# A change to a kernel

A Trainium2 kernel in Tile. Each change is traced through the code before it is run; then its result is given, and at the end why.

## The inputs

From the reference program:

~~~python
D_MODEL = 1024
BATCH = 1
SEQ = 256
DEPTH = 2
GRID_W = 64
CTX_LEN = 256
D_MIX = 1024
HEAD_DIM = 64
EPS = 1e-6
A_GROUPS = 4
A_WIDTH = A_GROUPS * HEAD_DIM
CHUNK = 128
B_HEADS = 8
B_KV_HEADS = 2
B_GROUP = B_HEADS // B_KV_HEADS
B_WIDTH = B_HEADS * HEAD_DIM
B_KV_WIDTH = B_KV_HEADS * HEAD_DIM
Q_BLOCK = 128
ATTN_SCALE = HEAD_DIM ** -0.5
ROPE_THETA = 10000.0
HALF_ROT = HEAD_DIM // 2
ROPE_FREQS = HALF_ROT // 2
C_HEADS = 4
C_WIDTH = C_HEADS * HEAD_DIM
M_CHUNK = 128
F_BIAS_LO = 3.0
F_BIAS_HI = 6.0
SPLIT_SIZES = (A_WIDTH, A_WIDTH, A_WIDTH,
               B_WIDTH, B_KV_WIDTH, B_KV_WIDTH, B_WIDTH,
               C_WIDTH, C_WIDTH, C_WIDTH, C_WIDTH, C_WIDTH, 4 * C_HEADS)
D_IN = 3 * A_WIDTH + 2 * B_WIDTH + 2 * B_KV_WIDTH + 5 * C_WIDTH + 4 * C_HEADS
N_MIXERS = 2
N_A_LAYERS = (DEPTH + 1) // 2
N_B_LAYERS = DEPTH // 2
ATTN_SCALE_2 = HEAD_DIM ** -0.5
A_DILATED = ((128, 1), (512, 4), (2048, 16))
A_N_GROUPS = 3
B_HEADS_2 = D_MODEL // HEAD_DIM
def setup_inputs(seed=0):
    out = dict(first_inputs(seed))
    for name, value in second_inputs(seed + 1).items():
        if name != "x":
            out[name + "_2"] = value
    return out
def setup_inputs(seed=0):
    import zlib
    import numpy as np
    out = dict(_drawn_inputs(seed))
    spreads = {}
    factors = {'b_ada': 4.506,
     'g_norm': 5.502,
     'b_s': 8.0,
     'g_q': 8.0,
     'g_k': 8.0,
     'g_head': 8.0,
     'norm_mix_2': 8.0,
     'norm_ffn_2': 4.813,
     'rel_bias_2': 4.696,
     'a_q_norm_2': 8.0,
     'a_k_norm_2': 8.0,
     'b_f_bias_2': 8.0,
     'b_q_norm_2': 8.0,
     'b_k_norm_2': 8.0,
     'router_group_b_2': 7.751,
     'router_expert_b_2': 8.0}
    for name, (base, spread) in spreads.items():
        noise = np.random.default_rng([zlib.crc32(name.encode()), seed]).standard_normal(out[name].shape)
        drawn = base * np.exp(spread * noise) if base else spread * noise
        out[name] = __import__('jax').numpy.asarray(drawn.astype(out[name].dtype))
    for name, factor in factors.items():
        out[name] = (out[name] * factor).astype(out[name].dtype)
    return out
~~~

## The kernel

This version passes the check below. Parts that the changes do not touch are left out, as marked.

~~~python
import math
from collections import deque
from contextlib import ExitStack
import numpy as np
import concourse.bass as bass
import concourse.tile as tile
from concourse import mybir
F32 = mybir.dt.float32
F16 = mybir.dt.float16
BF16 = mybir.dt.bfloat16
I32 = mybir.dt.int32
AF = mybir.ActivationFunctionType
OP = mybir.AluOpType
# ... lines 14 to 16 left out
WS = 256.0
# ... lines 18 to 105 left out
    at = [(g * 3 + k) * D + hf * 512 for hf in range(2) for g in range(3) for k in range(3)]
    w["a_w_in"] = np.stack([blocks(wa[:, c:c + 512]) for c in at])
    at = [k * D + hf * 512 for hf in range(2) for k in range(3)]
# ... lines 109 to 149 left out
    o, at = {}, 0
# ... lines 151 to 154 left out
class Stage:
    nw2, nw1, nh1, nk4, nraw = 6, 5, 6, 4, 4
    def __init__(self, ctx, tc, ap, coff, poff, loff):
# ... lines 158 to 160 left out
        self.rp = ctx.enter_context(tc.tile_pool(name="raw", bufs=1))
        self.wp = ctx.enter_context(tc.tile_pool(name="wts", bufs=1))
        self.dp = ctx.enter_context(tc.tile_pool(name="dr", bufs=1, space=bass.MemoryType.DRAM))
        self.wk = ctx.enter_context(tc.tile_pool(name="wk", bufs=1))
        self.sm = ctx.enter_context(tc.tile_pool(name="sm", bufs=1))
        self.mp = ctx.enter_context(tc.tile_pool(name="main", bufs=1))
        self.psb = {"mm": 2, "tr": 2, "s": 2, "o": 1, "ad": 1}
        self.pp = ctx.enter_context(tc.tile_pool(name="ps", bufs=1, space=PSUM))
# ... lines 169 to 176 left out
    def ps(self, tag, dt=F32):
        return self.pp.tile([128, 512], dt, name="ps_" + tag, tag=tag, bufs=self.psb[tag])
    def raw(self):
        return self.rp.tile([128, 4, 512], F32, name="raw", tag="raw", bufs=self.nraw)
    def big(self, dt=F32, shape=(8, 256)):
        return self.mp.tile([128, *shape], dt, name="big", tag="big", bufs=2)
    def qk(self, dt=F16, shape=(4, 4, 256)):
        return self.mp.tile([128, *shape], dt, name="qk", tag="qk", bufs=2)
# ... lines 185 to 190 left out
    def szb(self):
        return self.mp.tile([128, 512], F32, name="szb", tag="szb", bufs=2)
    def w2(self, n, shape=(512,)):
        return self._w(n, "w2", 512, shape, F32, self.nw2)
    def w1(self, n, shape=(256,)):
        return self._w(n, "w1", 256, shape, F32, self.nw1)
# ... lines 197 to 199 left out
        return self.wk.tile([128, D], F32, name=n, tag="k4", bufs=self.nk4)
    def k4h(self, n):
        return self.wk.tile([128, 2, D], F16, name=n, tag="k4", bufs=self.nk4)
# ... lines 203 to 208 left out
    def small(self, n, w, bufs=2):
# ... lines 210 to 220 left out
    def act(self, out, in_, func, **kw):
        return self.nc.scalar.activation(out, in_, func, **kw)
# ... lines 223 to 228 left out
    def stt(self, out, a, s, b, op0, op1):
        return self.nc.vector.scalar_tensor_tensor(out, a, s, b, op0=op0, op1=op1)
# ... lines 231 to 237 left out
        p = self.ps("mm").rearrange("p (a n) -> p a n", a=4)
# ... lines 239 to 257 left out
    def hilo(self, hi, lo, src, scale=1.0):
        self.act(hi, src, AF.Copy, scale=scale)
        if isinstance(scale, float) and scale == 1.0:
            self.tt(lo, src, hi, OP.subtract)
        else:
            self.stt(lo, src, scale, hi, OP.mult, OP.subtract)
# ... lines 264 to 267 left out
    def lane(self, name, gens, depth=2):
        if name not in self.lanes:
            self.lanes[name] = (deque(), deque(), depth)
            self.turn.append(name)
# ... lines 272 to 278 left out
    def step(self, force=False):
        for _ in range(len(self.turn)):
# ... lines 281 to 283 left out
            while len(act) < depth and wait:
                act.append(wait.popleft())
            if act and (force or act[0][1] <= self.clock):
                e = act.popleft()
                if self.advance(e):
                    act.append(e)
# ... lines 290 to 311 left out
    def after(self, g):
        self.posts.append([g, self.clock])
    def settle(self, force=False):
        old, self.posts = self.posts, []
        keep = []
        for e in old:
            if not (force or e[1] <= self.clock) or self.advance(e):
                keep.append(e)
# ... lines 320 to 327 left out
    def setup(self):
# ... lines 329 to 338 left out
        cs = self.w1("cs")[:, :24].rearrange("p (c k) -> p c k", c=3)
        o, _ = self.poff["c1"]
        src = self.params[:, o:o + 24].rearrange("p (c k) -> p c k", c=3)
        self.act(cs, src, AF.Tanh, scale=0.5)
        self.stt(cs, cs, 1.0, src, OP.add, OP.mult)
# ... lines 344 to 356 left out
    def wtile(self, tag, shape=(4, 512), dt=F16):
        return self.wp.tile([128, *shape], dt, name=tag, tag=tag, bufs=4)
    def fetch(self, src, halves=range(2)):
        raws = []
        for hf in halves:
# ... lines 362 to 364 left out
            raws.append(raw.rearrange("p (k n) -> p k n", k=4))
        return raws
    def split_w(self, wh, wl, raw, on=None):
        self.act(wh, raw, AF.Copy, scale=WS)
        (on or self.nc.vector).scalar_tensor_tensor(wl, raw, WS, wh, op0=OP.mult, op1=OP.subtract)
    def conv_steps(self, raws, halves, n=2):
        for raw in raws:
            wh, wl = self.wtile("wh"), self.wtile("wl")
            halves.append((wh, wl))
            N = raw.shape[2]
            for k in range(0, 4, n):
                self.split_w(wh[:, k:k + n, :N], wl[:, k:k + n, :N], raw[:, k:k + n])
                yield
    def conv(self, raws, n=2):
        halves = []
        for _ in self.conv_steps(raws, halves, n):
            pass
        return halves
    def load_w(self, src):
        halves, raws = [], self.fetch(src)
        self.convq.append((halves, self.conv_steps(raws, halves)))
        return halves
    def need(self, w):
        while any(h is w for h, _ in self.convq):
# ... lines 389 to 395 left out
    def proj_k(self, o, x, T, w, n0, n1, k, start, stop):
        xh, xl = x
        t = slice(T * 128, T * 128 + 128)
        wh, wl = w[k // 4]
        self.mm(o, xh[:, k, t], wh[:, k % 4, n0:n1], start, False)
        self.mm(o, xh[:, k, t], wl[:, k % 4, n0:n1], False, False)
        self.mm(o, xl[:, k, t], wh[:, k % 4, n0:n1], False, stop)
    def proj(self, x, T, w, n0, n1, post, n=0, a=0, ks=range(8)):
        self.need(w)
        p = self.ps("mm")
# ... lines 406 to 437 left out
    def ada_feat(self, blk, l, v0, gname, res):
        w = self.ap["w_ada" if blk == 0 else "w_ada_2"][l]
        def done(p):
            sb = self.w2("adasb")
            self.act(sb, p, AF.Copy)
# ... lines 443 to 448 left out
            for r in range(2) if blk == 0 else (2,):
# ... lines 450 to 452 left out
                self.stt(a, m[:, 1], 1.0, self.P(f"{gname}_{l}"), OP.add, OP.mult)
                res.append((a, m[:, 0]))
        return self.ada(blk, [(w[:, v0 * D:(v0 + 2) * D], 4)], None, done)
    def ada_quarters(self, gname, res):
        w, z, n = self.ap["w_ada_0"], self.cz, D // 4
        for r in range(2):
            m = self.cp.tile([128, 2, 8], F32, name=f"mod000{r}")
            a = self.cp.tile([128, 8], F32, name=f"modA000{r}")
            res.append((a, m[:, 0], m[:, 1]))
        for h in range(4):
# ... lines 463 to 473 left out
            sb = self.w1("adasb")
            self.act(sb[:64], p[:64, :n], AF.Copy)
# ... lines 476 to 481 left out
            for r, (a, sh, sc) in reversed(list(enumerate(res))):
                self.tt(sc[:, c], qv[:, 1, :, r], bias[:, 1, c], OP.add)
                self.stt(a[:, c], sc[:, c], 1.0, self.P(f"{gname}_0")[:, c], OP.add, OP.mult)
                self.tt(sh[:, c], qv[:, 0, :, r], bias[:, 0, c], OP.add)
            yield
    def mod_pair(self, xs, T, mods, xT, h):
# ... lines 488 to 494 left out
        for k in range(2):
            kk, c = 2 * h + k, slice(256 * k, 256 * k + 256)
            if k:
                self.ts(v[:, c], p[:, c], A[:, kk:kk + 1], OP.mult, B[:, kk:kk + 1], OP.add)
            else:
                self.act(v[:, c], p[:, c], AF.Identity, scale=A[:, kk:kk + 1], bias=B[:, kk:kk + 1])
        vv = v.rearrange("p (k w) -> p k w", k=2)
        xh, xl = (t[:, 2 * h:2 * h + 2, T * 128:T * 128 + 256] for t in xT)
        self.act(xh, vv, AF.Copy)
        self.tt(xl, vv, xh, OP.subtract)
    def ada_gate(self, blk, parts, scales, res):
        nc = self.nc
        wn, bn = ("w_ada", "b_ada") if blk == 0 else ("w_ada_2", "b_ada_2")
        segs = [(self.ap[wn][l][:, v * D:(v + 1) * D], 2) for l, v in parts]
        def bias():
            brow = self.w2("brow")
            for i, (l, v) in enumerate(parts):
                for j in range(2):
                    q = 32 * (2 * i + j)
                    nc.sync.dma_start(brow[q:q + 1, :], self.ap[bn][l:l + 1, v * D + j * 512:v * D + j * 512 + 512])
            return brow
        def done(p):
            sb = self.w2("adasb")
            for i, (l, v) in enumerate(parts):
                self.act(sb[64 * i:64 * i + 64], p[64 * i:64 * i + 64], AF.Copy, scale=scales[i])
            for i, (l, v) in enumerate(parts):
                for r in range(2 if blk == 0 and l == 0 else 1):
                    scr = self.dp.tile([1, D], F32, name=f"gs{blk}{l}{v}{r}")
                    for j in range(2):
                        q = 32 * (2 * i + j) + r + 2 * blk
                        nc.sync.dma_start(scr[:, j * 512:(j + 1) * 512], sb[q:q + 1, :])
                    res[l, v, r] = scr
        return self.ada(blk, segs, bias, done)
    def gate_bc(self, scr, n, g=None):
        if g is None:
            g = self.w2("gate")
        self.nc.gpsimd.dma_start(g, bass.AP(tensor=scr.tensor, offset=scr.offset + n * 512, ap=[[0, 128], [1, 512]]))
        return g
    def rstd_row(self, x, out):
        sq = self._w("sq", "w2", D, (D,), BF16, self.nw2)
        ss = self.small("ss", 1, 4)
        self.act(sq, x, AF.Square, scale=1.0 / 32, accum_out=ss)
        self.rpow(out, ss, EPS)
    def square(self, T, n, x):
        if n == 0:
            self.ssq[T] = self.small("ssq", 2, 4)
        sq = self._w("sqh", "w1", 512, (512,), BF16, self.nw1)
        self.act(sq, x, AF.Square, scale=1.0 / 32, accum_out=self.ssq[T][:, n:n + 1])
    def rstd2(self, T, r=None):
        ss = self.ssq[T]
        if r is None:
            r = self.small("rs", 1, 4)
        s = self.small("ss", 1, 4)
        self.stt(s, ss[:, 0:1], EPS, ss[:, 1:2], OP.add, OP.add)
        self.rpow(r, s, None)
        return r
    def normed(self, T, x):
        r = self.rstd2(T)
        y = self.k4("xn")
        a = self.ts(y[:, 0:512], x[:, 0:512], r, OP.mult)
        b = self.act(y[:, 512:1024], x[:, 512:1024], AF.Copy, scale=r)
        self.tail = (a.ins, b.ins)
        return y
    def xhat(self, x, inplace=False):
        r = self.small("rs", 1, 4)
        self.rstd_row(x, r)
        y = x if inplace else self.k4("xn")
        self.ts(y, x, r, OP.mult)
        return y
    def mod_T(self, xn, mods, xT, T):
        A, B = mods
        c = slice(T * 128, T * 128 + 128)
        for k0 in (0, 4):
            p = self.ps("tr")
            half = xn[:, k0 * 128:k0 * 128 + 512]
            half = half.rearrange("p (k n) -> p k n" if isinstance(xT, tuple) else "p (n k) -> p k n", k=4)
            for k in range(4):
                self.tr(p[:, k * 128:(k + 1) * 128], half[:, k])
            if isinstance(xT, tuple):
                v = self.w2("nv")
                out = [v[:, k * 128:(k + 1) * 128] for k in range(4)]
            else:
                out = [xT[:, k0 + k, c] for k in range(4)]
# ... lines 578 to 584 stand in the diff
            if isinstance(xT, tuple):
                xh, xl = xT
                vv = v.rearrange("p (k w) -> p k w", k=4)
                self.nc.vector.tensor_copy(xh[:, k0:k0 + 4, c], vv)
                self.nc.gpsimd.tensor_tensor(xl[:, k0:k0 + 4, c], vv, xh[:, k0:k0 + 4, c], op=OP.subtract)
    def head_rstd(self, p, H, eps_scale, sq=None):
        if sq is None:
            sq = self.w2("hsq", (H, 64)) if H > 4 else self.w1("hsq", (H, 64))
        ss = self.small("hss", H, 3)
        self.act(sq.rearrange("p h d -> p (h d)"), p, AF.Square, scale=0.125)
        self.nc.vector.tensor_reduce(ss, sq, axis=AX.X, op=OP.add)
        r = self.small("hr", H, 3)
        self.rpow(r, ss, EPS * eps_scale)
        return r
    def head_scale(self, out, x, r, H):
        self.late_pool = self.nc.gpsimd.tensor_tensor(out, x, r, op=OP.mult).ins
    def resid(self, dst, p, gt, on=None):
        t = self.w2("rsd")
        self.tt(t, p, gt, OP.mult)
        (on or self.nc.vector).tensor_tensor(dst, dst, t, op=OP.add)
    def y_T(self, y, T, k0):
        n = y.shape[1] // 128
        q = self.ps("tr")
        for k in range(n):
            self.tr(q[:, k * 128:(k + 1) * 128], y[:, k * 128:(k + 1) * 128])
        c = slice(T * 128, T * 128 + 128)
        qq = q[:, :n * 128].rearrange("p (k t) -> p k t", k=n)
        self.hilo(self.yT[0][:, k0:k0 + n, c], self.yT[1][:, k0:k0 + n, c], qq, 1.0 / 16)
    def silu(self, out, p):
        self.act(out, p, AF.Tanh, scale=0.5 / WS)
        self.stt(out, out, 1.0, p, OP.add, OP.mult)
    def logsig(self, a, z, w, s):
        nc = self.nc
        self.act(z, a, AF.Abs)
        self.act(z, z, AF.Exp, scale=-1.0)
        self.ts(w, z, 2.0, OP.add)
        nc.vector.reciprocal(w, w)
        self.tt(z, z, w, OP.mult)
        self.tt(w, z, z, OP.mult)
        self.ts(s, w, 1.0 / 17, OP.mult, 1.0 / 15, OP.add)
        for k in (13, 11, 9, 7, 5, 3, 1):
            self.tt(s, s, w, OP.mult)
            self.ts(s, s, 1.0 / k, OP.add)
        self.tt(s, s, z, OP.mult)
        self.ts(a, a, 0.0, OP.min)
        self.stt(a, s, -2.0, a, OP.mult, OP.add)
class Block1(Stage):
    def layer_w(self, l):
        return [self.ap[f"w_{n}_{l}"] for n in SEQ] + [self.ap[f"w_out_{l}"][n] for n in range(2)]
    def layer(self, l, xT, W, order, load_x, gates, follow, last, first=None):
        nc, sm, lp = self.nc, self.sm, self.mp
        ap = self.ap
        full = range(2) if l else range(4)
        K = self.layer_w(l)
        W = dict(enumerate(W))
        def load(i):
            W[i] = self.load_w(K[i])
        k8_ = self.x4(F32, (4, 256))
        ck, cq = self.x4(F16, (2, 2, 512)), self.x4(F16, (2, 2, 512))
        kv = self.x4(F16, (4, 512))
        sz_, gc_ = self.x4(F32, (4, 256)), self.x4(F32, (4, 256))
        qTs = [self.x4(F16, (4, 512)) for _ in range(2)]
        m16 = self.qk(F16, (4096,))
        m32 = self.qk(F32, (2048,))
        cgs = lp.tile([128, 4, 2, 64], F32, name="cgs", tag="cgs")
        tabs = {}
        def tables():
            for m, nm in enumerate("qk"):
                cg, sg = cgs[:, 2 * m], cgs[:, 2 * m + 1]
                self.tt(cg, self.C("cos" + nm).rearrange("p (t d) -> p t d", t=2),
                        self.P(f"g{nm}r_{l}")[:, None, :].to_broadcast([128, 2, 64]), OP.mult)
                self.tt(sg, self.C("sin" + nm).rearrange("p (t d) -> p t d", t=2),
                        self.P(f"g{nm}s_{l}")[:, None, :].to_broadcast([128, 2, 64]), OP.mult)
                tabs[nm] = (cg, sg)
        gqc = lp.tile([128, 1], F32, name="gqc8", tag="gqc8")
        self.ts(gqc, self.P(f"gqc_{l}"), 0.125, OP.mult)
        def rope(x, H, T, nm, o, t2):
            cg, sg = tabs[nm]
            self.tt(o, x, cg[:, T][:, None, :].to_broadcast([128, H, 64]), OP.mult)
            xv = x.rearrange("p h (c e f) -> p h c e f", c=2, e=2)
# ... lines 665 to 676 left out
        self.yT = tuple(yTs)
        done = set()
        KPOS = [256, 384, 0, 128]
        def post_kv(p, T):
            self.stt(G[:, T, :], p[:, 256:272], 1.0 / WS, self.P(f"bg_{l}"), OP.mult, OP.add)
            kn = self.w1("kn", (2, 64))
            r = self.head_rstd(p[:, 0:128], 2, WS * WS, kn)
            self.hilo(vh[:, T, :], vl[:, T, :], p[:, 128:256], 1.0 / WS)
            pv = p[:, 0:128].rearrange("p (h d) -> p h d", d=64)
            rb = r[:, :, None].to_broadcast([128, 2, 64])
            if T < 2:
                rope(pv, 2, T, "k", kn, self.w1("rt", (2, 64)))
# ... lines 689 to 711 left out
        def post_ckv(p, T):
            self.act(k8[T], p[:, :256], AF.Copy, scale=0.125 / WS)
            self.hilo(cvh[:, T, :, 0:64], cvl[:, T, :, 0:64],
                      p[:, 256:512].rearrange("p (h d) -> p h d", d=64), 1.0 / WS)
# ... lines 716 to 718 left out
        def post_cq(p, T):
            qs = self.w1("cqs")
            self.act(qs, p[:, :256], AF.Copy, scale=1.0 / WS)
            self.act(gc[T], p[:, 256:512], AF.Tanh, scale=0.5 / WS)
            yield 2.5
            to_T(qs, cqTh, cqTl, T)
        def post_z(p, T):
            t = self.w1("szc")
            self.silu(t, p[:, 0:256])
            self.silu(sz[T], p[:, 256:512])
            self.stt(gc[T], gc[T], 1.0, t, OP.add, OP.mult)
# ... lines 730 to 736 left out
        def post_q(p, T):
            o = self.w2("qo", (8, 64))
            r = self.head_rstd(p, 8, WS * WS, o)
            qs = self.w2("qs")
            self.act(qs, p, AF.Copy)
# ... lines 742 to 759 left out
        def post_bz(p, T):
            t = self.w2("szb")
            self.silu(t, p)
            yb = ybs[T]
            self.stt(yb, yb, 0.5 / WS, t, OP.mult, OP.mult)
# ... lines 765 to 772 left out
        for i, nm in enumerate(SEQ):
            if nm == "gmlp":
# ... lines 775 to 778 left out
                self.hilo(ws2[0], ws2[1], wsr, WS)
# ... lines 780 to 782 left out
            for n, T in enumerate(order if nm in ("kv", "ckv") or i == 0 and first else full):
# ... lines 784 to 795 left out
                self.proj(xT, T, W[i], 0, 272 if nm == "kv" else 512, lambda p, T=T: posts[nm](p, T), stages[nm], 1)
# ... lines 797 to 804 left out
        for r in g:
            t = self.x4(F32, (2, 512))
            pre.append([self.gate_bc(r, n, t[:, n]) for n in range(2)])
# ... lines 808 to 815 left out
        raws, nxt = [], []
        for T in full:
            self.until(lambda: (T, 0) in done and (T, 1) in done and (T, 2) in done)
            with self.tc.issue_after(self.late_pool):
                res[T] = load_x(T)
            for n in range(2):
                tail = (T, n) >= (full[-2], 1)
                if (T, n) == (full[-2], 1):
                    raws = self.fetch(last[0])
                self.proj(self.yT, T, W[7 + n], 0, 512, lambda p, T=T, n=n: post_o(p, T, n), 8, 0 if tail else 1)
                if T == full[-1]:
                    nxt.append(self.conv(raws))
                    if n == 0:
                        raws = self.fetch(last[1])
        return nxt
    def attention(self, T, q, kTh, kTl, vh, vl, ybs):
# ... lines 832 to 836 left out
        def pair(j):
# ... lines 838 to 843 left out
            for a in range(2):
# ... lines 845 to 847 left out
                self.act(e[:, :nk], s[a][:, :nk], AF.Exp, bias=mx, scale=1.0, accum_out=den[:, 4 * a + j:4 * a + j + 1])
                es.append(e)
            yield 2.8
            eT = []
            for a in range(2):
# ... lines 853 to 858 left out
                eT.append((eh, el))
# ... lines 860 to 872 left out
            if j == 3:
                rec = self.small("rec", 8)
                nc.vector.reciprocal(rec, den)
                yb = self.szb() if T < 2 else self.mp.tile([128, 512], F32, name="yb", tag=("lf", "cgs")[T - 2])
# ... lines 877 to 880 left out
    def gmlp(self, l, T, p, wsh, wsl, sz, done):
# ... lines 882 to 884 left out
        self.act(u, p, AF.Copy, scale=1.0 / WS)
        self.act(t, p, AF.Square, scale=1.0 / WS)
        self.ts(t, t, 0.044715, OP.mult, 1.0, OP.add)
        self.tt(t, t, u, OP.mult)
        self.act(t, t, AF.Tanh, scale=math.sqrt(2.0 / math.pi))
        self.stt(u, t, 1.0, u, OP.add, OP.mult)
# ... lines 891 to 894 left out
        xc = self.w1("xc", (4, 64))
        self.tt(xc, v, mu[:, :, None].to_broadcast([128, 4, 64]), OP.subtract)
        r = self.head_rstd(xc.rearrange("p g d -> p (g d)"), 4, 4.0)
        uz = self.w1("uz")
        self.stt(uz, u[:, :256], 0.25 / WS, sz, OP.mult, OP.mult)
        yield 5.0
        vn = self.w1("vn", (4, 64))
# ... lines 902 to 904 left out
        self.act(vnh, vn, AF.Copy)
        self.tt(vnl, vn, vnh, OP.subtract)
# ... lines 907 to 911 left out
        ya = self.w1("ya")
        self.stt(ya.rearrange("p (g d) -> p g d", d=64), s[:, :256].rearrange("p (g d) -> p g d", d=64),
                 1.0 / WS, self.P(f"bs_{l}")[:, :, None].to_broadcast([128, 4, 64]), OP.mult, OP.add)
# ... lines 915 to 918 left out
    def mlstm(self, l, G, k8, kTh, kTl, qTh, qTl, cvh, cvl, gc, full, done, m16, m32):
# ... lines 920 to 929 left out
        def stab():
# ... lines 931 to 938 left out
            for i2 in range(2):
# ... lines 940 to 950 left out
                for i in (2 * i2, 2 * i2 + 1):
                    o = 256 * (i % 2)
                    X.append(self.w2("X")[0:64].rearrange("p (n t) -> p n t", n=4))
                    M.append(self._w("M", "h1", 256, (2, 128), F32, self.nh1)[0:64])
# ... lines 955 to 958 left out
            for i in range(4):
# ... lines 960 to 974 left out
                self.act(Xi[:, 0], Mi[:, 0], AF.Exp, scale=-1.0, bias=mprev)
                self.act(Xi[:, 1], mt, AF.Exp, scale=-1.0)
# ... lines 977 to 998 left out
        def state(i):
            Xc = saved[i][1]
            kws = []
            for d in range(2):
                T = (FO[i], BO[i])[d]
                kw = self.w1("kw", (4, 64))
# ... lines 1005 to 1008 left out
                self.act(kwh, kw, AF.Copy)
                self.tt(kwl, kw, kwh, OP.subtract)
                kws.append((T, kwh, kwl))
# ... lines 1012 to 1032 left out
            self.tt(nl, CTn, nh, OP.subtract)
# ... lines 1034 to 1036 left out
        def out(T, d):
# ... lines 1038 to 1041 left out
            if d == 0:
# ... lines 1043 to 1049 left out
                for a in range(2):
                    self.act(sv[:, a], ps[a][:, :256].rearrange("p (j t) -> p j t", j=2), AF.Copy)
# ... lines 1052 to 1089 left out
            self.stt(dn, num[:, :, 64], -1.0, num[:, :, 64], OP.mult, OP.max)
# ... lines 1091 to 1093 left out
            if d == 0:
                cur["h"] = self.w1("hs", (4, 64))
                self.tt(cur["h"], num[:, :, 0:64], dnb, OP.mult)
                return
            h2 = self.w1("h2", (4, 64))
# ... lines 1099 to 1101 left out
            yc = self.w1("yc")
            self.stt(yc, h2.rearrange("p h d -> p (h d)"), 0.25 / WS, gc[T], OP.mult, OP.mult)
# ... lines 1104 to 1110 left out
    def run(self):
# ... lines 1112 to 1127 left out
        xs, K0, xT = {}, self.layer_w(0), [xtiles()]
        ada = self.ada_quarters("gn", m0)
        next(ada)
        W = [self.conv(self.fetch(K0[0], [0]))]
        xs[2] = self.xhat(loader(rows)(2, nc.sync), inplace=True)
        next(ada)
        for T in (3, 0, 1):
            xs[T] = self.xhat(loader(rows)(T, nc.sync), inplace=True)
        p0 = {T: self.ps(t) for T, t in ((2, "mm"), (3, "mm"), (0, "s"), (1, "s"))}
        for h in range(4):
            for T in (2, 0):
                self.mod_pair(xs, T, m0[T // 2], xT[0], h)
                if T:
                    next(ada, None)
                for t in (T, T + 1):
                    for k in (2 * h, 2 * h + 1):
                        self.proj_k(p0[t][:, :272], xT[0], t, W[0], 0, 272, k, k == 0, k == 7)
                if T:
                    next(ada, None)
                if h == 0 and T:
                    raws = self.fetch(K0[0], [1])
            if h == 0:
                W[0] += self.conv(raws)
            if h == 2:
                W.append(self.load_w(K0[1]))
                self.setup_rest()
        b1 = 16.0 / WS
        self.adaq.append(self.ada_gate(0, [(0, 2), (1, 2)], [b1, b1], st["g"]))
        self.adaq.append(self.ada_feat(0, 1, 0, "gn", st["m1"]))
        self.adaq.append(self.ada_feat(1, 0, 0, "nm", st["m", 0]))
        def gates0():
            while len(st["m1"]) < 2:
                self.tick(0, 1)
            xT.append(xtiles())
            return st["g"][0, 2, 0], st["g"][0, 2, 1]
        def follow0(T, x):
# ... lines 1164 to 1167 left out
            self.mod_T(xn, st["m1"][T // 2], xT[1], T)
            self.done.add(("x", T))
        W = self.layer(0, xT[0], W, (2, 3, 0, 1), loader(rows), gates0, follow0, self.layer_w(1)[:2], p0)
        self.adaq.append(self.ada_gate(1, [(0, 2), (0, 5)], [b1, 1.0], st["g", 0]))
        self.adaq.append(self.ada_feat(1, 0, 3, "nf", st["f", 0]))
        gf = []
        def gates1():
# ... lines 1175 to 1178 left out
            for n in range(2):
                gf.append(t[:, n])
# ... lines 1181 to 1183 left out
            self.xT = (x2[:, 0], x2[:, 1])
            return (st["g"][1, 2, 0],)
        def follow1(T, x):
            r = self.rstd2(T)
            for n in range(2):
                c = slice(n * 512, n * 512 + 512)
                self.stt(x[:, c], x[:, c], r, gf[n], OP.mult, OP.mult)
# ... lines 1191 to 1194 left out
            self.mod_T(xn, st["m", 0][0], self.xT, T)
            self.done.add(("x", T))
        self.W01 = self.layer(1, xT[1], W, (0, 1, 2, 3), loader(xd), gates1, follow1,
                              [self.ap["a_w_in"][n] for n in range(2)])
class Block2(Block1):
    def run2(self):
# ... lines 1201 to 1222 left out
        b1 = 16.0 / WS
        for i in range(2):
            if i == 0:
                self.adaq.append(self.ada_feat(1, 1, 0, "nm", st["m", 1]))
                self.adaq.append(self.ada_gate(1, [(1, 2), (1, 5)], [b1, 1.0], st["g", 1]))
# ... lines 1228 to 1241 left out
    def load_late(self):
        m, n = self.loff["wr_0"][0], self.loff["_n"]
        self.late = [self.szb(), self.szb()]
        self.nc.gpsimd.dma_start(self.late[0][:, :m], self.ap["late"][:, :m])
        self.nc.gpsimd.dma_start(self.late[1][:, :n - m], self.ap["late"][:, m:])
    def mixer(self, i):
        st = self.st
        if i:
            x2 = self.x2()
            self.xT = (x2[:, 0], x2[:, 1])
            self.done = set()
        xT = self.xT
        mods = st["m", i][0]
        def norm(T):
            with self.tc.issue_after(self.ada_last):
                self.mod_T(self.xn[T], mods, xT, T)
            self.done.add(("x", T))
            yield
        if i == 0:
            wo = self.dilated(xT)
        else:
            wo = self.fox(xT, norm)
# ... lines 1264 to 1306 left out
    def qk2(self, xT, w, gain, hi, lo, n):
        def post(p, T):
            r = self.head_rstd(p, 8, WS * WS)
            qn = self.w2("qn2")
            self.act(qn, p, AF.Copy)
# ... lines 1312 to 1319 left out
        def tile_(T):
            self.proj(xT, T, w, 0, 512, lambda p: post(p, T), n, 1)
# ... lines 1322 to 1327 left out
        for T in range(2):
# ... lines 1329 to 1331 left out
    def v2(self, xT, w, n):
        t = self.x4(F16, (2, 2, 512))
        hi, lo = t[:, 0], t[:, 1]
        def post(p, T):
            self.hilo(hi[:, T], lo[:, T], p, 1.0 / WS)
            yield
        for T in range(2):
            self.proj(xT, T, w, 0, 512, lambda p, T=T: post(p, T), n, 1)
        return hi, lo
    def attn2(self, q, k, v, bias, nm, den, U, tail, extra=None):
# ... lines 1342 to 1344 left out
        def pair(j):
# ... lines 1346 to 1356 left out
            for p, h in zip(s, hs):
                e = self.w2("e2")
                bt = bias(h)
                for T, (c0, c1) in enumerate(spans):
                    nc.vector.tensor_tensor_reduce(e[:, c0:c1], p[:, c0:c1], bt[:, 256 - (c1 - c0):256], op0=OP.add,
                                                   op1=OP.min, scale=-1.0, scalar=1e38, accum_out=nm[:, T, h:h + 1])
                for T, (c0, c1) in enumerate(spans):
                    self.act(e[:, c0:c1], e[:, c0:c1], AF.Exp, scale=-1.0, bias=nm[:, T, h:h + 1],
                             accum_out=den[:, T, h:h + 1])
                es.append(e)
            yield 2.5
            eT = []
            for a in range(2):
# ... lines 1370 to 1375 left out
                eT.append((eh, el))
                yield (1.0, 1.8)[a]
            for a, h in enumerate(hs):
# ... lines 1379 to 1388 left out
                if hh == 3:
                    self.act(U[:, :, b4 * 4:b4 * 4 + 4, :], ov, AF.Copy)
                if not a:
                    yield 0.3
                elif j == 3:
                    yield from tail()
        return [pair(j) for j in range(4)]
    def dilated(self, xT):
# ... lines 1397 to 1406 left out
        def merge(hf, g, Us):
# ... lines 1408 to 1414 left out
            w0, w1 = sm16("w0"), sm16("w1")
            self.tt(w0, mm, NM[:, 0, :, hs], OP.subtract)
            self.tt(w1, mm, NM[:, g, :, hs], OP.subtract)
            self.act(w0, w0, AF.Exp)
            self.act(w1, w1, AF.Exp)
# ... lines 1420 to 1422 left out
            self.tt(t, w1, DN[:, g, :, hs], OP.mult)
# ... lines 1424 to 1426 left out
            else:
                nc.vector.reciprocal(Z, Z)
                self.tt(w0, w0, Z, OP.mult)
                self.tt(w1, w1, Z, OP.mult)
            for T in range(2):
                on = nc.vector if g == 2 and T == 0 else nc.gpsimd
                on.tensor_tensor(Us[0][:, T], Us[0][:, T], w0[:, T, :, None].to_broadcast([128, 8, 64]), op=OP.mult)
                self.tt(Us[g][:, T], Us[g][:, T], w1[:, T, :, None].to_broadcast([128, 8, 64]), OP.mult)
# ... lines 1435 to 1452 left out
        for hf in range(2):
            Us = []
            for g in range(3):
# ... lines 1456 to 1458 left out
                q, qt = self.qk2(xT, W.pop(n), self.g8["a"], qk[:, 0], qk[:, 1], 4)
                k, kt = self.qk2(xT, W.pop(n + 1), self.P("ak"), qk[:, 2], qk[:, 3], 4)
# ... lines 1461 to 1473 left out
                v = self.v2(xT, W.pop(n + 2), 5)
# ... lines 1475 to 1477 left out
                Us.append(u)
# ... lines 1479 to 1481 left out
    def fox(self, xT, norm):
# ... lines 1483 to 1489 left out
        W[0] = self.W0
        wr = self.w1("wfr", (8, 16))
        nc.sync.dma_start(wr.rearrange("p k n -> p (k n)"), self.ap["b_w_f"])
        with self.tc.issue_after(self.tail[0]), self.tc.issue_after(self.tail[1]):
# ... lines 1494 to 1496 left out
        def ft(T):
            def post(p):
                self.stt(lf[:, T], p, 1.0 / WS, self.L("bf"), OP.mult, OP.add)
                yield
            self.proj(xT, T, wf, 0, 16, post)
        NC = self.mp.tile([128, 256], BF16, name="nc3", tag="nc3")
        s3 = self.mp.tile([128, 16], BF16, name="s3", tag="s3")
        def forget():
            tz = self.w1("lz", (3, 32))
            tz = [tz[:, a] for a in range(3)]
            self.logsig(lf.rearrange("p t h -> p (t h)"), *tz)
            l3 = self.w1("l3", (6, 32)).rearrange("p (t a) h -> p t a h", t=2)
# ... lines 1509 to 1517 left out
            cs = self.w1("cs2")
            lv = self._w("lv", "w1", 512, (256,), BF16, self.nw1)
            nc.vector.memset(NC, 0.0)
            self.ts(cs[:96], c[:96, :256], -1.0, OP.mult)
            for a in range(3):
# ... lines 1523 to 1525 left out
                if a < 2:
                    self.tt(cs[:96], cs[:96], lv[:96], OP.subtract)
# ... lines 1528 to 1542 left out
        for hf in range(2):
            qk = self.qk()
            q, qt = self.qk2(xT, W.pop(n), self.g8["b"], qk[:, 0], qk[:, 1], 4)
            k, kt = self.qk2(xT, W.pop(n + 1), self.P("bk"), qk[:, 2], qk[:, 3], 4)
# ... lines 1547 to 1558 left out
            v = self.v2(xT, W.pop(n + 2), 5)
# ... lines 1560 to 1566 left out
    def x_T(self, T, n):
# ... lines 1568 to 1571 left out
        self.act(self.fT[:, 4 * n:4 * n + 4, T * 128:T * 128 + 128], p.rearrange("p (k t) -> p k t", k=4), AF.Copy)
# ... lines 1573 to 1583 left out
    def router(self, T, r):
# ... lines 1585 to 1593 left out
        lt = self.w1("lt")[:, :128]
# ... lines 1595 to 1598 left out
        self.stt(lg, p[:, :20], r, self.rb, OP.mult, OP.add)
        v = lg.rearrange("p (g e) -> p g e", g=5)
        df, rk = self.w1("df")[:, :80].rearrange("p (g a b) -> p g a b", g=5, a=4), tl("rk", 5, 4)
        after = self.L("tie")[:, None].to_broadcast([128, 5, 16])
        self.tt(df, v[:, :, None, :].to_broadcast([128, 5, 4, 4]), v[:, :, :, None].to_broadcast([128, 5, 4, 4]),
                OP.subtract)
# ... lines 1605 to 1612 left out
        self.stt(sel.rearrange("p (g e) -> p g e", g=4), rk[:, 1:5], 1.5, gb, OP.is_lt, OP.mult)
        self.rt[T] = (lg, rk, gb, sel)
    def gates(self, T, out):
# ... lines 1616 to 1624 left out
        for a in range(2):
            self.stt(ts_, rk[:, 1:5], float(a), gb, OP.is_equal, OP.mult)
# ... lines 1627 to 1629 left out
        self.tt(d, v[:, 1:2], v[:, 0:1], OP.subtract)
        self.act(d, d, AF.Exp)
        self.stt(w, d, 1.0, gs, OP.add, OP.mult)
# ... lines 1633 to 1635 left out
        self.stt(g, rk[:, 1:5], 0.0, g, OP.is_equal, OP.add)
        self.stt(g, g, w, gb, OP.mult, OP.mult)
    def split_x(self, T, r):
        hi, lo = self.nhl[T] = [self._w("nhl", "w2", 1024, (1024,), F16, self.nw2) for _ in range(2)]
        x = self.x[T]
        self.act(hi, x, AF.Copy, scale=r)
        if T == 0:
            self.split_lo(T, r)
    def split_lo(self, T, r):
        hi, lo = self.nhl[T]
        self.stt(lo, self.x[T], r, hi, OP.mult, OP.subtract)
# ... lines 1647 to 1654 left out
    def onehot(self, c, T, half=None):
# ... lines 1656 to 1671 left out
    def moe_gu(self, i, P, part=range(8)):
# ... lines 1673 to 1682 left out
    def moe_dn(self, i, P):
        ws = self.W2["dn", P] = []
        for a in range(2):
            t = (self.qk(F32, (8, 256)) if P % 2 else self.big()).rearrange("p (f n) d -> p f (n d)", f=2)
            self.nc.sync.dma_start(t, self.ap["w_down"][i, 2 * P + a].rearrange("(p f) n -> p f n", p=128))
            ws.append(t)
    def moe(self, i):
        nc, tc = self.nc, self.tc
        ap, st = self.ap, self.st
        CAP = 64
# ... lines 1693 to 1696 left out
        with tc.issue_after(self.last_mm):
            self.gather0(0)
            self.warm(5)
        with tc.issue_after(self.last_mm):
            self.place(1)
        oh = self.onehot(0, 1, 0)
        with tc.issue_after(oh.ins):
            self.split_lo(1, self.rx[:, 1:2])
        self.gather0(1)
        def modulate(d, p, k, n):
            if n % 2:
                return self.act(d, p, AF.Identity, scale=A[:, k:k + 1], bias=B[:, k:k + 1])
            return self.ts(d, p, A[:, k:k + 1], OP.mult, B[:, k:k + 1], OP.add)
        def gather(c, half=None):
            h, n = (0, 256) if half is None else (128 * half, 128)
            if c not in xg:
                xg[c] = [self.wtile(t, (4, 256), F32) for t in ("wh", "wl")]
# ... lines 1714 to 1721 left out
        xg[0] = [self.wtile(t, (4, 256), F32) for t in ("wh", "wl")]
# ... lines 1723 to 1725 left out
        with tc.issue_after(ins.ins):
# ... lines 1727 to 1732 left out
        ones128 = self.onesh.to_broadcast([128, 128])
        self.mm(cps[:, 0:16], ones128, sel[0], True, False)
        self.mm(cps[:, 0:16], ones128, sel[1], False, True)
        cmax = self.keep("cmax", 1)
        nc.vector.tensor_reduce(cmax, cps[:, 0:16], axis=AX.X, op=OP.max)
        cnt = self.mp.tile([1, 1], I32, name="cnt", tag="cnt")
        nc.vector.tensor_copy(cnt, cmax[0:1])
        g3 = self.keep("g3", 2, 16, 3, dt=F16)
        gr = self.w1("grest", (2, 16))
        with tc.issue_after(ins.ins):
            for T in range(2):
                self.gates(T, self.gr[:, T])
        nc.vector.tensor_copy(gr, self.gr)
        for a in range(3):
            nc.vector.tensor_copy(g3[:, :, :, a], gr)
            if a < 2:
                self.tt(gr, gr, g3[:, :, :, a], OP.subtract)
        gs = self.keep("gs", 8)
        OHT = []
        def oh1(P, T):
            c = 256 * T + 128 * (P % 2)
            return OH[P // 2][:, c:c + 128]
        def slots():
            gp = self.ps("tr")
            for P in range(8):
                for T in range(2):
                    self.mm(gp[:, P * 6:P * 6 + 6], oh1(P, T),
                            g3[:, T, 2 * P:2 * P + 2].rearrange("p e a -> p (e a)"), T == 0, T == 1)
            gs3 = self.keep("gs3", 8, 2, 3)
            nc.vector.tensor_copy(gs3.rearrange("p a e b -> p (a e b)"), gp[:, :48])
            for e in range(2):
                r = slice(64 * e, 64 * e + 64)
                self.tt(gs[r], gs3[r, :, e, 0], gs3[r, :, e, 1], OP.add)
                self.tt(gs[r], gs[r], gs3[r, :, e, 2], OP.add)
            for P2 in range(4):
                q = self.ps("tr", F16)
                for P in (2 * P2, 2 * P2 + 1):
                    for T in range(2):
                        n = (P - 2 * P2) * 2 + T
                        nc.tensor.transpose(q[:, n * 128:(n + 1) * 128], oh1(P, T), self.identh)
                if P2 % 2 == 0:
                    OHT.append(self._w("OHT", "w2", 1024, (1024,), F16, self.nw2))
                self.act(OHT[-1][:, P2 % 2 * 512:P2 % 2 * 512 + 512], q, AF.Copy)
        Y, up, ohs = {}, {}, {}
        def gate_up(P):
            p = up[P] = self.ps("mm")
            wg = W.pop(("gu", P))
            x = xg[P // 2]
            for k in range(8):
                for a in range(2):
                    xs = slice((2 * (P % 2) + a) * CAP, (2 * (P % 2) + a) * CAP + CAP)
                    self.mm(p[64 * a:64 * a + 64].rearrange("p (m n) -> p m n", m=2), x[k // 4][:, k % 4, xs], wg[a][k], k == 0, k == 7,
                            tile_position=(0, 64 * a))
            return self.last_mm
        def down(P, n, hT):
            wd = W["dn", P] if n == 0 else W.pop(("dn", P))
            oh = ohs[P]
            o = self.ps("tr")
            for f in range(2):
                for a in range(2):
                    self.mm(o[64 * a:64 * a + 64], hT[:, f * 128 + 64 * a:f * 128 + 64 * a + 64],
                            wd[a][:, f, n * 512:n * 512 + 512], f == 0, f == 1, tile_position=(0, 64 * a))
            self.hilo(oh[:, 0, n * 512:n * 512 + 512], oh[:, 1, n * 512:n * 512 + 512], o, gs[:, P:P + 1])
        def scatter(P, ns):
            oh = ohs[P]
            for n in ns:
                for T in range(2):
                    if P == 0:
                        Y[T, n] = self.ps({(0, 0): "ad", (0, 1): "s", (1, 0): "o", (1, 1): "s"}[T, n])
                    for m in range(2):
                        c = 256 * (P % 4) + 128 * T
                        ins = self.mm(Y[T, n], OHT[P // 4][:, c:c + 128], oh[:, m, n * 512:n * 512 + 512], P == 0 and m == 0,
                                P == 7 and m == 1)
            return ins.ins
        def close(n):
            for T in range(2):
                c = slice(n * 512, n * 512 + 512)
                x = self.x[T][:, c]
                self.resid(x, Y[T, n], gb[n], nc.gpsimd if n == 0 else None)
                if i == 0:
# ... lines 1813 to 1818 stand in the diff
        gather(0, 1)
        gather(1)
# ... lines 1821 to 1826 stand in the diff
            t = self.w1("mt")
            self.act(t, p[:, :256], AF.Tanh, scale=0.5)
# ... lines 1829 to 1835 stand in the diff
            if P < 6:
                self.moe_gu(i, P + 2)
            if P == 7:
                with tc.issue_after(up_last):
                    scatter(P - 1, (0,))
            q = self.ps("tr")
            hv = h.rearrange("p (n f) -> p f n", f=2)
            for f in range(2):
                self.tr(q[:, f * 128:(f + 1) * 128], hv[:, f])
            hT = self.w1("mhT")
            self.act(hT, q[:, :256], AF.Copy)
# ... lines 1847 to 1853 stand in the diff
            elif P:
                scatter(P - 1, range(2))
            ohs[P] = self.k4h("oh")
            for n in range(2):
                down(P, n, hT)
            if P < 6:
                self.moe_dn(i, P + 2)
        self.xn = {}
        scatter(7, (0,))
        close(0)
        ins = scatter(7, (1,))
        close(1)
        if i == 0:
            self.adaq.append(self.ada_feat(1, 1, 3, "nf", st["f", 1]))
            self.adaraw.extend([self.raw, self.raw] + 2 * [lambda: self.big(F32, (4, 512))])
            with tc.issue_after(ins):
                self.tick(0, 4)
            self.ada_last = self.last_mm
    def overflow(self, i, cnt, CAP):
        nc, tc, ap, st, fT = self.nc, self.tc, self.ap, self.st, self.fT
        rv = nc.values_load(cnt, min_val=0, max_val=256)
        with tc.If(rv > CAP):
            for T in range(2):
                xn = self.k4("og")
                self.ts(xn, self.x[T], self.rx[:, T:T + 1], OP.mult)
                self.mod_T(xn, st["f", i][0], fT, T)
            over = self.small("over", 32, 1).rearrange("p (t e) -> p t e", t=2)
            for T in range(2):
                self.stt(over[:, T], self.posh[:, T], CAP + 0.5, self.gr[:, T], OP.is_gt, OP.mult)
            with tc.For_i(0, 16, 1) as e:
                raws = []
                for q in range(4):
                    t = self.wtile(("wh", "wl")[q % 2], (1024,), F32)
                    nc.sync.dma_start(t, ap["w_gu"][i, ds(e, 1)].rearrange("a p n -> p (a n)")[
                        :, q * 1024:q * 1024 + 1024])
                    raws.append(t.rearrange("p (m j n) -> p j m n", m=2, j=2))
                gc = self.small("gcol", 2)
                nc.vector.tensor_copy(gc[:, :, None], over[:, :, ds(e, 1)])
                hTs = []
                for T in range(2):
                    p = self.ps("tr")
                    for k in range(8):
                        self.mm(p.rearrange("p (m n) -> p m n", m=2), fT[:, k, T * 128:T * 128 + 128],
                                raws[k // 2][:, k % 2], k == 0, k == 7)
                    t = self.w1("mt")
                    self.act(t, p[:, :256], AF.Tanh, scale=0.5)
                    self.stt(t, t, 1.0, p[:, :256], OP.add, OP.mult)
                    h = self.w1("mh")
                    self.stt(h, t, 0.5, p[:, 256:512], OP.mult, OP.mult)
                    self.ts(h, h, gc[:, T:T + 1], OP.mult)
                    q = self.ps("tr")
                    for f in range(2):
                        self.tr(q[:, f * 128:(f + 1) * 128], h[:, f * 128:(f + 1) * 128])
                    hTs.append(self.w1("ohT"))
                    self.act(hTs[T], q[:, :256], AF.Copy)
                wd = []
                for f in range(2):
                    t = self.wtile(("wh", "wl")[f], (2, 512), F32)
                    nc.sync.dma_start(t.rearrange("p a n -> p (a n)"),
                                      ap["w_down"][i, ds(e, 1)].rearrange("a (f p) n -> p (a f) n", p=128)[:, f, :])
                    wd.append(t)
                for T in range(2):
                    for n in range(2):
                        y = self.ps("tr")
                        for f in range(2):
                            self.mm(y, hTs[T][:, f * 128:f * 128 + 128], wd[f][:, n], f == 0, f == 1)
                        g = self.gate_bc(st["g", i][i, 5, 0], n, self.k4("og")[:, :512])
                        self.resid(self.x[T][:, n * 512:(n + 1) * 512], y, g)
def build(tc, ap, coff, poff, loff):
    with ExitStack() as es:
        b = Block2(es, tc, ap, coff, poff, loff)
        b.run()
        b.run2()
def kernel(**inputs):
    import concourse.bacc as bacc
    from concourse.bass_utils import run_bass_kernel_spmd
    a = {n: np.asarray(v) for n, v in inputs.items()}
    P, C = param_arrays(a), const_arrays()
    poff, pn = offsets(P)
    coff, cn = offsets(C)
# ... lines 1934 to 1957 left out
~~~

## The check

Each version is built for the chip and then run in the instruction-level simulator with its race detector on. The run must end, and the outputs must be finite and agree with the reference within bounds. A version can fail by a data race, a semaphore race, a deadlock, NaN or inf, wrong values, a read of memory that it has not written, or a refusal by the build. The simulator fills memory that was never written with NaN and refuses most reads of bytes that still belong to an earlier tile. Tile gives a tile its slot at its first write; tiles of one tag take their slots in the order in which the code first writes them, while other ready work may be reordered; a deadlock over slots is found when the kernel is built. The race detector takes semaphore waits and drains, with what follows from them, as order. Queue order serves between TensorE's matmuls and transposes, except in the row-tile case below; on another engine it does not order a compute instruction's write after an earlier compute instruction's read, whatever the distance. It also counts as data races, when nothing orders them, two engines on one PSUM bank and 32-partition quadrant, reads included; two matmuls from different row tiles of one tiling mode into one bank and quadrant; and two Pool instructions in which different Q7 cores both read or both write the same 16 partitions, the cores being counted from each operand's start partition. A wait on an engine's compute instruction covers its earlier compute instructions. Most reads of SBUF or PSUM bytes last written under another tensor's name are refused, padding included.

## Change 1, to the kernel above

~~~diff
--- before.py
+++ after.py
@@ -578,7 +578,7 @@
             for k in range(4):
                 kk = k0 + k
                 src = p[:, k * 128:(k + 1) * 128]
-                if k % 2 and T and not isinstance(xT, tuple):
+                if k % 2 and (T or isinstance(xT, tuple)):
                     self.ts(out[k], src, A[:, kk:kk + 1], OP.mult, B[:, kk:kk + 1], OP.add)
                 else:
                     self.act(out[k], src, AF.Identity, scale=A[:, kk:kk + 1], bias=B[:, kk:kk + 1])
@@ -1813,6 +1813,9 @@
                     self.square(T, n, x)
                     if n:
                         self.xn[T] = self.normed(T, self.x[T])
+                        with tc.issue_after(self.tail[0]):
+                            for k in (2 * T, 2 * T + 1):
+                                self.stt(wl0[:, k], raws[1][:, k], WS, wh0[:, k], OP.mult, OP.subtract)
                 else:
                     nc.sync.dma_start(ap["out"][T * 128:(T + 1) * 128, c], x)
         gate_up(0)
@@ -1821,6 +1824,7 @@
         slots()
         for P in range(8):
             if P == 4:
+                gate_up(5)
                 self.overflow(i, cnt, CAP)
                 gb = [self.gate_bc(st["g", i][i, 5, 0], n) for n in range(2)]
             p = up.pop(P)
@@ -1829,7 +1833,7 @@
             self.stt(t, t, 1.0, p[:, :256], OP.add, OP.mult)
             h = self.w1("mh")
             self.stt(h, t, 0.5, p[:, 256:512], OP.mult, OP.mult)
-            if P < 7:
+            if P < 7 and P != 4:
                 up_last = gate_up(P + 1)
             if P < 2:
                 gather(P + 2)
@@ -1847,7 +1851,11 @@
             if P == 6 and i == 0:
                 raws = self.fetch(ap["b_w_in"][0])
             if P == 7 and i == 0:
-                self.W0 = self.conv(raws, 1)
+                self.W0 = self.conv(raws[:1], 1)
+                wh0, wl0 = self.wtile("wh"), self.wtile("wl")
+                self.W0.append((wh0, wl0))
+                for k in range(4):
+                    self.act(wh0[:, k], raws[1][:, k], AF.Copy, scale=WS)
             if P == 7:
                 with tc.issue_after(up_last):
                     scatter(P - 1, (1,))
~~~

### Trace

1. The hunks in order.
 - `mod_T`: the branch becomes `if k % 2 and (T or isinstance(xT, tuple))`. It touches the "tr" bank, the w2 tile `nv`, and A and B.
 - `close`: for i == 0 and n == 1, two `stt` per T write `wl0[:, k]` from `raws[1]` and `wh0`, under `issue_after(self.tail[0])`.
 - P == 4: `gate_up(5)` moves ahead of `overflow`. It touches tag "mm", `up[5]`, `W["gu", 5]` and `xg[2]`.
 - `if P < 7 and P != 4`: the old place of `gate_up(5)` is skipped.
 - P == 7: `conv` takes `raws[:1]`. The second pair `wh0, wl0` is made by hand, and `wh0` is written by four ScalarE copies.

2. `mod_T`, which cases move. For a non-tuple xT the condition reduces to `k % 2 and T`, as before, so `overflow` and `follow0` keep their paths. For a tuple, k = 1 and 3 now take `self.ts(out[k], src, A[:, kk:kk + 1], OP.mult, B[:, kk:kk + 1], OP.add)`, for T = 0 and T = 1 alike. With k0 = 4, kk is 5 and 7, inside the 8 columns. The arithmetic is A*src + B, the same as Identity with scale and bias.

3. Is the new operand form legal? There is one tensor input in PSUM, `src`, and two fp32 [128,1] scalars; the output is the fp32 SBUF slice `v[:, k*128:...]`. The Trainium skill's PSUM page allows VectorE one tensor input from PSUM and does not count pointer scalars. `mod_pair` uses the same form on p, A and B. Legal.

4. Do ScalarE and VectorE now meet on one PSUM bank? The four slices of p share one 2 KiB bank and all quadrants, and read against read also counts as a collision. Both engines read one tile, and Tile serializes any same-bank pair of two engines within a tensor, so each `ts` waits for the `act` before it and the reverse. The matmul side is held by the same tracking. Closed, at some cost in time.

5. `v` is now filled by two engines. `self.nc.vector.tensor_copy(xh[...], vv)` reads all 512 columns: columns 0-127 and 256-383 from ScalarE, the rest from VectorE. These are recorded reads after writes, so waits are generated. GpSimd then reads vv and xh after all of them. No column is left unwritten.

6. `gate_up(5)` at P == 4: are its weights present? `moe_gu(i, P + 2)` at P = 3 makes key ("gu", 5), and `W.pop(("gu", P))` comes one trip later. At P = 4, `moe_gu(i, 6)` still follows the pop, as before. `x = xg[P // 2]` is `xg[2]`, gathered by `gather(P + 2)` at P = 0; `xg[3]` comes at P = 1. Both are ready.

7. "mm" slots, of which there are two. P = 3 pops `up[3]`, reads it, then calls `gate_up(4)`. At P = 4 the early `gate_up(5)` takes the slot of `up[3]`, whose readers `t`, `stt` and `h` all stand in trip 3. `up[4]` and `up[5]` are then both live. Does `overflow` need "mm"? Its matmul tiles are `self.ps("tr")` and `mod_T` also uses "tr". So no third "mm" tile is wanted while both are held. At P = 5, `up.pop(5)` finds the entry and `gate_up(6)` takes the slot of `up[4]`, which was read in trip 4. No cycle.

8. Does the early call disturb `overflow`'s weight tiles? `xg[0..3]` fill the four slots of "wh" and of "wl". `overflow` asks per iteration for two "wh" and two "wl" for `raws`, then one of each for `wd`. `xg[0]` and `xg[1]` are finished by P = 2 (`gate_up(3)`), giving two slots. After the change `xg[2]` has also had its last reader before the conditional, so `wd` may take a third slot. Its reuse waits on the matmuls of `gate_up(5)`, which are earlier in code and need nothing from the conditional. `xg[3]` stays live for P = 6 and 7, and its slot is not handed out. No added wait.

9. `up_last`. At P = 4 it keeps the value from trip 3; P = 5 and P = 6 set it again. It is printed as used only at P == 7, where it is the matmul of `gate_up(7)`. Accumulation flags of `up[5]` are start at k == 0 and stop at k == 7, in its own bank, and the a = 0 and 1 halves are column tiles on different quadrants. The intervening matmuls of `overflow` go to other tiles, and two live tiles never share a bank. Its partial sums are complete before the conditional.

10. P == 7: shapes. `fetch(ap["b_w_in"][0])` gives two entries viewed "p (k n) -> p k n" with k = 4. `conv(raws[:1], 1)` returns a one-entry list and the append makes two, as `proj_k`'s `w[k // 4]` needs. `wh0[:, k]` is [128,512] fp16. The width of `raws[1]` is set in left-out lines of `fetch`; its consumer, `qk2` on `self.W0`, projects columns 0 to 512, so 512 wide is consistent. Values: `act(..., scale=WS)` then raw*WS - wh, the same pair of operations as `split_w`.

11. Names. `raws`, `wh0` and `wl0` are locals of `moe` read by the nested `close`, which assigns none of them. `close` is called only after the P loop. The branch reading them needs i == 0, the case in which P == 6 and P == 7 assign them. For i == 1 nothing reads them. No unbound name.

12. Is all of `wl0` written before use? T = 0 covers `k in (0, 1)`, T = 1 covers (2, 3). Each reads `wh0[:, k]` written by ScalarE in trip 7 and `raws[1][:, k]` from DMA; Tile has both as tracked dependencies. The consumer is `W[0] = self.W0` in `fox`, later in code, so PE waits on these writes. `self.W0` is not in `convq`, so `need` leaves it alone.

13. Does delayed first writing upset the slots of "wl"? Order after trip 7 is conv's wl, then `wl0` in `close(1)`. Between them stand `scatter(6, (1,))`, `down`, `scatter(7, ...)` and `close(0)`, none of which calls `wtile`. So `wl0` is the next "wl" writer. All `xg` tiles have their last reader in `gate_up(7)` at P = 6 or earlier.

14. Raw slots: `raws[1]` now lives until `close(1)`. In the printed lines the next writers of "raw" are the two `self.raw` of `adaraw`, appended after `close(1)`; two held plus two new make the four of `nraw`. Even if a slot had to be awaited, the stt that frees it depends on ScalarE, DMA, `tail[0]` and the last readers of the "wl" slot that it takes (step 13), all earlier. No loop.

15. The edge `issue_after(self.tail[0])`. `tail[0]` is `a.ins`, the VectorE `ts` of `normed`, so the VectorE `stt` run behind it in queue order. `normed(0)` sets it for T = 0 and `normed(1)` for T = 1. `a` needs the residual and rstd, nothing from `wl0`; no cycle. `fox` later uses the tail of T = 1 as before.

16. Engine neighbours of the new `stt`: both SBUF inputs start at partition 0, the scalar is the float WS, and the output is SBUF fp16. The two inputs share a quadrant, so the VectorE hang case does not arise. The early ScalarE copies and late VectorE subtracts touch disjoint tiles from `normed`'s `y`.

17. Weighing. No hunk leaves a byte unwritten, an unordered pair or an over-held slot. The riskiest access is the alternating ScalarE and VectorE read of one PSUM bank in `mod_T`, closed by per-tensor bank serialization; next is `wl0`'s late first write, closed by the absence of another "wl" writer before `close(1)`. The left-out lines of `moe_gu` and `fetch` leave some residue. The forecast is a pass.

Verdict before the run: it passes the check (chance of passing: 87 in 100).

### Result

The version passed the check. It also gave the right result on a Trainium2 chip.

## Why change 1 passed

A near version deadlocked:

~~~text
DeadlockException: Deadlock detected!
Tile szb_10484 (needed by I-10485, InstTensorScalarPtr from kernel.py::230) is waiting for a slot of tag 'szb' (without tag= or offset=, a tile's tag is its name) of pool 'main' (bufs=2); all of that tag's slots are held by szb_6231, szb_6232.
Tile mt_10592 (needed by I-10517, BassTileConditionalBlock from kernel.py::1883) is waiting for a slot of tag 'w1' of pool 'wk' (bufs=5); only 1 of that tag's slots is held (by mt_10481), but this control-flow block can't start until as many are free as its body uses.
[cut]
~~~

From that version to this one:

~~~diff
--- before.py
+++ after.py
@@ -1825,4 +1825,6 @@
         for P in range(8):
             if P == 4:
+                gate_up(5)
+                self.overflow(i, cnt, CAP)
                 gb = [self.gate_bc(st["g", i][i, 5, 0], n) for n in range(2)]
             p = up.pop(P)
@@ -1830,10 +1832,8 @@
             self.act(t, p[:, :256], AF.Tanh, scale=0.5)
             self.stt(t, t, 1.0, p[:, :256], OP.add, OP.mult)
-            h = self.szb()[:, :256] if P == 4 else self.w1("mh")
+            h = self.w1("mh")
             self.stt(h, t, 0.5, p[:, 256:512], OP.mult, OP.mult)
-            if P < 7:
+            if P < 7 and P != 4:
                 up_last = gate_up(P + 1)
-            if P == 4:
-                self.overflow(i, cnt, CAP)
             if P < 2:
                 gather(P + 2)
~~~

The riskiest place is the conditional block in `overflow` at P == 4. The message gives the rule: the block cannot start until as many slots of a tag are free as its body uses. Its body writes `mt`, `mh` and `ohT` for each T, six tiles of tag w1, which has 5 slots.

In the near version the block stood after `t` and `h`. One w1 slot, held by `mt_10481`, was enough to stop it. That tile's last reader is the `stt` that writes `h`, and `h` asked for a `szb` slot. Both were held by `szb_6231` and `szb_6232`, likely the two tiles of `load_late`. They are likely kept for later `self.L` reads, such as `self.L("bf")` in `fox`, which stand after the block. So `h` waited on `szb`, the block on `mt`, and the `szb` holders, on that reading, on code behind the block.

Here `gate_up(5)` and then `self.overflow(i, cnt, CAP)` stand before `p = up.pop(P)`, so trip 4 has written no w1 tile when the block starts, and trip 3's are read by earlier code. `h` returns to `self.w1("mh")` and needs no `szb` slot. `up[4]` and `up[5]` stay in the two "mm" banks, and the body takes only "tr".

The trace in hindsight. The forecast was right. Steps 7 and 8 decided it for the moved `gate_up(5)`: they tested "mm", "wh" and "wl" against the body of `overflow`, and the recounts hold: two "mm" tiles live, two raw tiles plus one `wd` tile of each weight tag per iteration, `gather(2)` at P = 0. The trace never tested w1 across the block, one of the two tags in the near version's message, nor the rule that a block waits for its slots beforehand. Steps 10, 14 and 17 leaned on left-out lines of `fetch`, `adaraw` users and `moe_gu`; the pass settles those doubts for the build and simulator. Recounted against the code, step 2 is false on `follow0`: it passes `xT[1]` from `xtiles()`, whose `xT[0]` `mod_pair` unpacks into `xh, xl`, and `proj_k` needs such a pair, so this xT is a tuple and its k = 1 and 3 move to `self.ts` as well. That did no harm, since steps 3 to 5 hold for that call too.

To carry over. When work moves across a Tile conditional block, list for each tag the block's body uses the tiles still live at its start, and, where they leave fewer slots free than the body uses, check that enough of them are freed by readers that wait neither on anything in the block nor on anything that can only come after it, such as a slot that only code after the block frees.
